# A change to a kernel

A Trainium2 kernel in Tile. Each change is traced through the code before it is run; then its result is given, and at the end why.

## The inputs

From the reference program:

~~~python
D_MODEL = 1024
BATCH = 1
SEQ = 256
DEPTH = 2
GRID_W = 64
CTX_LEN = 256
N_MIXERS = 2
N_A_LAYERS = (DEPTH + 1) // 2
N_B_LAYERS = DEPTH // 2
N_DENSE_LAYERS = (DEPTH + 1) // 2
N_MOE_LAYERS = DEPTH // 2
EPS = 1e-6
NEG_BIG = -1e30
HG_HEADS = 8
HG_DK = 128
HG_DV = D_MODEL // HG_HEADS
HG_FDIM = HG_HEADS * HG_DK
HG_IN_DIM = 3 * HG_FDIM + 2 * D_MODEL
HG_CHUNK = 32
SW_HEADS = 16
SW_KV_HEADS = 4
SW_GROUP = SW_HEADS // SW_KV_HEADS
SW_HEAD_DIM = 64
SW_Q_DIM = SW_HEADS * SW_HEAD_DIM
SW_KV_DIM = SW_KV_HEADS * SW_HEAD_DIM
SW_WINDOW = 128
SW_BLOCK = 128
ROPE_THETA = 10000.0
D_FF = 2816
N_EXPERTS = 8
TOP_K = 2
D_EXPERT = 3584
kernel_name = 'hybrid_hgrn2_swa_moe_diffusion_trunk'
_drawn_inputs = setup_inputs
def setup_inputs(seed: int = 0) -> dict:
    key = jax.random.key(seed)
    ks = jax.random.split(key, 20)
    d = D_MODEL
    nrm = lambda k, shape, s: jax.random.normal(k, shape, jnp.float32) * s
    return {
        'x': nrm(ks[0], (BATCH, SEQ, d), 1.0),
        'c': nrm(ks[1], (BATCH, d), 1.0),
        'ctx': nrm(ks[2], (BATCH, CTX_LEN, d), 1.0),
        'c_ctx': nrm(ks[3], (d,), 1.0),
        'w_mod': nrm(ks[4], (DEPTH, d, 6 * d), 0.5 * d ** -0.5),
        'b_mod': nrm(ks[5], (DEPTH, 6 * d), 0.01),
        'hg_w_in': nrm(ks[6], (N_A_LAYERS, d, HG_IN_DIM), d ** -0.5),
        'hg_lb_logits': nrm(ks[7], (N_A_LAYERS, 2, HG_FDIM), 1.0),
        'hg_norm_w': 1.0 + nrm(ks[8], (N_A_LAYERS, HG_DV), 0.1),
        'hg_w_out': nrm(ks[9], (N_A_LAYERS, d, d), d ** -0.5),
        'sw_w_qkv': nrm(ks[10], (N_B_LAYERS, d, SW_Q_DIM + 2 * SW_KV_DIM), d ** -0.5),
        'sw_q_norm': 1.0 + nrm(ks[11], (N_B_LAYERS, SW_HEAD_DIM), 0.1),
        'sw_k_norm': 1.0 + nrm(ks[12], (N_B_LAYERS, SW_HEAD_DIM), 0.1),
        'sw_sink': nrm(ks[13], (N_B_LAYERS, SW_HEADS), 1.0),
        'sw_w_out': nrm(ks[14], (N_B_LAYERS, SW_Q_DIM, d), SW_Q_DIM ** -0.5),
        'ff_w_gate_up': nrm(ks[15], (N_DENSE_LAYERS, d, 2 * D_FF), d ** -0.5),
        'ff_w_down': nrm(ks[16], (N_DENSE_LAYERS, D_FF, d), D_FF ** -0.5),
        'moe_router': nrm(ks[17], (N_MOE_LAYERS, d, N_EXPERTS), d ** -0.5),
        'moe_w_gate_up': nrm(ks[18], (N_MOE_LAYERS, N_EXPERTS, d, 2 * D_EXPERT), d ** -0.5),
        'moe_w_down': nrm(ks[19], (N_MOE_LAYERS, N_EXPERTS, D_EXPERT, d), D_EXPERT ** -0.5),
    }
def setup_inputs(seed=0):
    import zlib
    import numpy as np
    out = dict(_drawn_inputs(seed))
    spreads = {}
    factors = {'sw_q_norm': 8.0, 'sw_k_norm': 8.0, 'sw_sink': 8.0}
    for name, (base, spread) in spreads.items():
        noise = np.random.default_rng([zlib.crc32(name.encode()), seed]).standard_normal(out[name].shape)
        drawn = base * np.exp(spread * noise) if base else spread * noise
        out[name] = jnp.asarray(drawn.astype(out[name].dtype))
    for name, factor in factors.items():
        out[name] = (out[name] * factor).astype(out[name].dtype)
    return out
~~~

## The kernel

This version passes the check below. Parts that the changes do not touch are left out, as marked.

~~~python
from contextlib import ExitStack, nullcontext
import numpy as np
import concourse.bass as bass
import concourse.tile as tile
from concourse import mybir
F32 = mybir.dt.float32
F32R = mybir.dt.float32r
I32 = mybir.dt.int32
U32 = mybir.dt.uint32
AF = mybir.ActivationFunctionType
ALU = mybir.AluOpType
AX = mybir.AxisListType
PSUM = bass.MemoryType.PSUM
P = 128
D = 1024
KB = D // P
NT = 512
NCTX = 256
EPS = 1e-6
HEADS = 8
LEVELS = (1, 2, 4, 8, 16, 32, 64)
FB = 22
SW_H = 16
NE = 8
DE = 3584
EB = DE // P
EC = DE // 512
BIG = 3.0e38
HALF = (slice(0, NCTX), slice(NCTX, NT))
PE_MOD1 = (10, 11)
DVE_MOD1 = tuple(c for c in range(24) if c // 2 not in PE_MOD1)
def view(ap, off, dims):
    return bass.AP(tensor=ap.tensor, offset=ap.offset + off, ap=[list(ap.ap[0])] + [list(d) for d in dims])
class Trunk:
    def __init__(self, tc, ctx, ins, out):
        self.tc, self.nc, self.ins, self.out, self.ctx = tc, tc.nc, ins, out, ctx
        self.const = ctx.enter_context(tc.tile_pool(name="const", bufs=1))
        self.stream = ctx.enter_context(tc.tile_pool(name="stream", bufs=2))
        self.psum = ctx.enter_context(ExitStack())
        self.resident = ctx.enter_context(ExitStack())
        self.hp, self.xp = (self.pool(ctx, n, "right") for n in ("hp", "xp"))
        self.work = self.pool(self.resident, "work", "right")
        self.slots = {"raw": [(self.stream, 4)], "whi": [(self.stream, 2)], "wlo": [(self.stream, 2)]}
        self.turn = {"raw": 0, "whi": 0, "wlo": 0}
    def pool(self, es, name, side=None):
        return es.enter_context(self.tc.tile_pool(name=name, bufs=1, side=side, reuse_waits="tile"))
    def banks(self, **tags):
        self.psum.close()
        self.ps = self.psum.enter_context(self.tc.tile_pool(name="ps", bufs=1, space=PSUM, reuse_waits="tile"))
        self.tags = tags
    def bank(self, tag):
        return self.ps.tile([P, NT], F32, name="ps_" + tag, tag=tag, bufs=self.tags[tag])
    def more(self, pool, **bufs):
        for tag, n in bufs.items():
            self.slots[tag].append((pool, n))
            self.turn[tag] = 0
    def slot(self, tag, dtype):
        at = self.turn[tag]
        self.turn[tag] = (at + 1) % sum(n for _, n in self.slots[tag])
        for pool, n in self.slots[tag]:
            if at < n:
                if pool is None:
                    return self.x[:, 0].rearrange("p k n -> p (k n)")
                return pool.tile([P, 2048], dtype, name=tag, tag=tag, bufs=n)
            at -= n
    def fewer(self):
        for tag in self.slots:
            self.slots[tag] = self.slots[tag][:1]
            self.turn[tag] = 0
    def raw(self, src, n, pieces=(0,)):
        t = self.slot("raw", F32)
        m = n // len(pieces)
        for i in pieces:
            self.nc.sync.dma_start(t[:, i * m:(i + 1) * m], src[:, i * m:(i + 1) * m])
        return t[:, :n]
    def split_into(self, hi, lo, x, pieces=(0,)):
        m = x.shape[1] // len(pieces)
        for i in pieces:
            at = slice(i * m, (i + 1) * m)
            self.nc.scalar.activation(hi[:, at], x[:, at], AF.Copy)
            self.nc.vector.tensor_tensor(lo[:, at], x[:, at], hi[:, at].bitcast(F32), op=ALU.subtract)
    def weights(self, src, n, pool=None, pieces=(0,), loads=(0,)):
        r = self.raw(src, n, loads)
        if pool:
            hi, lo = (pool.tile([P, 2048], F32R, name=t, tag=t, bufs=2) for t in ("ohi", "olo"))
        else:
            hi, lo = self.slot("whi", F32R), self.slot("wlo", F32R)
        self.split_into(hi[:, :n], lo[:, :n], r, pieces)
        return hi[:, :n], lo[:, :n]
    def mm3(self, out, l, r, first, last):
        mm = self.nc.tensor.matmul
        mm(out, l[0], r[0], start=first, stop=False)
        mm(out, l[0], r[1], start=False, stop=False)
        mm(out, l[1], r[0], start=False, stop=last)
    def keep_warm(self, t, x, n):
        for _ in range(n):
            self.nc.tensor.matmul(t[:, :x.shape[1]], self.ones, x, start=True, stop=True)
    def setup(self):
        nc = self.nc
        c = self.const
        self.ident = c.tile([P, P], F32, name="ident")
        nc.sync.dma_start(self.ident, self.ins["ident"])
        ct = c.tile([P, KB, 2], F32, name="ct")
        nc.sync.dma_start(ct, self.ins["cT"])
        self.x = self.xp.tile([P, 2, KB, 256], F32, name="x")
        for d in range(0, KB, 2):
            nc.sync.dma_start(self.x[:, :, d:d + 2], self.ins["xT"][:, :, d:d + 2])
        self.bmod = c.tile([P, 2, 48], F32, name="bmod")
# ... lines 109 to 111 left out
        self.ones = c.tile([P, P], F32, name="ones")
        nc.vector.memset(self.ones, 1.0)
        self.cs = c.tile([P, KB, 32], F32, name="cs")
        nc.vector.memset(self.cs, 0.0)
        sg = c.tile([P, KB, 2], F32, name="sg")
        nc.scalar.activation(sg, ct, AF.Sigmoid)
        nc.vector.tensor_tensor(self.cs[:, :, 0:2], ct, sg, op=ALU.mult)
        self.warm = c.tile([P, 2], F32, name="warm")
        nc.vector.memset(self.warm, EPS)
        self.sqacc, self.rstd = [None, None], [None, None]
        self.h = [self.hp.tile([P, KB, NT], F32R, name=n) for n in ("hhi", "hlo")]
        self.mod = [c.tile([P, 48, 2], F32, name=f"mod{i}") for i in range(2)]
    def modulation(self, layer, cc, tag="a"):
        nc = self.nc
        part = self.bank(tag)
        for kh in range(2):
            w = self.raw(self.ins["wmod0"][cc - 1, kh] if layer == 0 else self.ins["wmod1"][PE_MOD1.index(cc), kh], 2048).rearrange("p (k n) -> p k n", k=4)
            for j in range(4):
                nc.tensor.matmul(part[32 * j:32 * j + 32, :], self.cs[:, kh * 4 + j, :], w[:, j, :],
                                 start=(kh == 0), stop=(kh == 1), tile_position=(0, 32 * j))
        psb = self.work.tile([P, NT], F32, name="psb", tag="psb", bufs=2)
        nc.scalar.copy(psb, part)
        def finish():
            tr = self.bank(tag)
            for f in range(4):
                nc.tensor.transpose(tr[:, f * P:(f + 1) * P], psb[:, f * P:(f + 1) * P], self.ident)
            m = self.mod[layer][:, cc * 4:cc * 4 + 4, :]
            nc.vector.tensor_reduce(m, tr.rearrange("p (f j m) -> p f m j", f=4, j=4)[:, :, 0:2, :], axis=AX.X, op=ALU.add)
            self.modbias(layer, cc * 4, 4)
        return finish
    def modulation_block(self, d, tag):
# ... lines 143 to 147 left out
        psb = self.work.tile([P, NT], F32, name="psb", tag="psb", bufs=2)[:, :256]
        nc.scalar.copy(psb, part)
        def finish():
            tr = self.bank(tag)[:, :256]
            for f in range(2):
                nc.tensor.transpose(tr[:, f * P:(f + 1) * P], psb[:, f * P:(f + 1) * P], self.ident)
            m = self.mod[0][:, 2 * d:2 * d + 2]
            nc.vector.tensor_reduce(m, tr.rearrange("p (f j m) -> p f m j", f=2, j=4)[:, :, 0:2, :], axis=AX.X, op=ALU.add)
            self.modbias(0, 2 * d, 2)
        return finish
    def modbias(self, layer, f, n):
        m = self.mod[layer][:, f:f + n, :]
        b = self.bmod[:, layer, f:f + n].unsqueeze(2).to_broadcast([P, n, 2])
        self.nc.vector.tensor_tensor(m, m, b, op=ALU.add)
    def modulation1(self, n):
        nc = self.nc
        c = DVE_MOD1[n]
        w = self.raw(self.ins["wmod1t"][n], 2048).rearrange("p (b k) -> p b k", b=2)
        for b in range(2):
            for who in range(2):
                nc.vector.scalar_tensor_tensor(self.junk, w[:, b], 1.0, self.crow[:, who], op0=ALU.mult, op1=ALU.mult,
                                               accum_out=self.mod[1][:, 2 * c + b, who:who + 1])
        self.modbias(1, 2 * c, 2)
    def mcol(self, layer, part, d, who):
        f = 2 * d + part if layer == 0 and part < 2 else part * 8 + d
        return self.mod[layer][:, f, who:who + 1]
    def squares(self, d, s, first=0, last=KB - 1):
        nc = self.nc
        sq = self.norm_tile()
        if d == last:
            self.preload(self.sqacc[s][:, 0:1])
        nc.scalar.activation(sq, self.x[:, s, d], AF.Square)
        if d == first:
            self.sqacc[s] = sq
        else:
            nc.vector.tensor_tensor(self.sqacc[s], self.sqacc[s], sq, op=ALU.add)
    def preload(self, x):
        self.nc.scalar.activation(self.warm[:, 1:2], x, AF.Abs_reciprocal_sqrt)
    def normalizer(self, s):
        ssq = self.bank("c")[:, :256]
        self.nc.tensor.matmul(ssq, self.ones, self.sqacc[s], start=True, stop=True)
        self.rstd[s], ms, tmp = (self.norm_tile() for _ in range(3))
        self.rsqrt(self.rstd[s], ssq, 1.0 / D, ms, tmp)
    def norm_tile(self):
        return self.work.tile([P, 256], F32, name="norm", tag="norm", bufs=6)
    def rsqrt(self, out, x, scale, ms, tmp):
        nc = self.nc
        nc.scalar.activation(out, x, AF.Abs_reciprocal_sqrt, scale=scale, bias=self.warm[:, 0:1])
        nc.vector.tensor_scalar(ms, x, scale, EPS, op0=ALU.mult, op1=ALU.add)
        nc.vector.tensor_tensor(tmp, out, out, op=ALU.mult)
        nc.vector.scalar_tensor_tensor(tmp, tmp, -0.5, ms, op0=ALU.mult, op1=ALU.mult)
        nc.vector.scalar_tensor_tensor(out, tmp, 1.5, out, op0=ALU.add, op1=ALU.mult)
    def modulated(self, layer, part, s, blocks=range(KB)):
        nc = self.nc
        hi, lo = self.h
        for d in blocks:
            u = self.norm_tile()
            scale, shift = self.mcol(layer, part + 1, d, 1 - s), self.mcol(layer, part, d, 1 - s)
            nc.vector.scalar_tensor_tensor(u, self.x[:, s, d], scale, self.rstd[s], op0=ALU.mult, op1=ALU.mult)
            nc.scalar.activation(hi[:, d, HALF[s]], u, AF.Identity, bias=shift)
            nc.vector.scalar_tensor_tensor(lo[:, d, HALF[s]], u, shift, hi[:, d, HALF[s]].bitcast(F32), op0=ALU.add, op1=ALU.subtract)
    def residual(self, layer, part, d, y, s):
        x = self.x[:, s, d]
        self.nc.vector.scalar_tensor_tensor(x, y, self.mcol(layer, part, d, 1 - s), x, op0=ALU.mult, op1=ALU.add)
    def hgrn2(self):
        nc, ins = self.nc, self.ins
        with ExitStack() as es:
# ... lines 215 to 217 left out
            masks = vp.tile([P, 5, 32], mybir.dt.uint8, name="masks")
            normw = vp.tile([P, P], F32, name="normw")
            V, G = [None] * 4, [None] * 4
            def tok_major(src, c):
                acc = [self.bank("a") for _ in range(2)]
                w = [t.rearrange("p (k n) -> p k n", k=KB) for t in self.weights(src[c], 2048)]
                for i in range(4):
                    for k in range(KB):
                        self.mm3(acc[i // 2][:, i % 2 * 256:i % 2 * 256 + 256], [t[:, k, i * P:(i + 1) * P] for t in h],
                                 [t[:, k, :] for t in w], k == 0, k == KB - 1)
                return acc
            def begin():
                with ExitStack() as es_st:
# ... lines 231 to 233 left out
                    rstd, tmp = (st.tile([P, NT], F32, name=n) for n in ("rstd", "tmp"))
                    square = lambda: st.tile([P, NT], F32, name="sq", tag="sq", bufs=5)
# ... lines 236 to 246 left out
                    xn = st.tile([P, KB, NT], F32, name="xn")
                    for s in range(2):
# ... lines 249 to 254 left out
                        nc.vector.tensor_tensor(xn[:, 0, at], self.x[:, s, 0], r, op=ALU.mult)
                    both = lambda t: t.rearrange("p (s n) -> p s n", s=2)
                    va = [self.bank(t) for t in "aabb"]
                    acc = [self.bank("a") for _ in range(3)]
                    cols = lambda d: (slice(d % 2 * 640, d % 2 * 640 + 256), slice(d % 2 * 640 + 256, d % 2 * 640 + 640))
                    def ready(d):
                        nonlocal r, w
# ... lines 262 to 273 left out
                        for at in (wv, wh):
                            nc.scalar.activation(w[0][:, at], r[:, at], AF.Copy)
                            made = (nc.vector if d else nc.gpsimd).tensor_tensor(w[1][:, at], r[:, at], w[0][:, at].bitcast(F32), op=ALU.subtract)
                        if d == 0:
                            nc.vector.tensor_tensor(both(xn[:, 1]), self.x[:, :, 1], both(rstd), op=ALU.mult)
# ... lines 279 to 287 left out
                    for d in range(KB):
                        now = [[t[:, at] for t in w] for at in cols(d)]
                        more = d == 0 or d % 2 == 1 and d < KB - 1
                        if more:
                            finish = self.modulation_block(1, "c") if d == 0 else self.modulation(0, (d + 1) // 2, "c")
                        for i in range(4):
                            self.mm3(va[i][:, :256], [t[:, d, i * P:(i + 1) * P] for t in h], now[0], d == 0, d == KB - 1)
# ... lines 295 to 300 left out
                    V[0] = vp.tile([P, 4, 256], F32, name="V", tag="V", bufs=2)
# ... lines 302 to 307 left out
            def values(c):
                V[c] = vp.tile([P, 4, 256], F32, name="V", tag="V", bufs=2)
                for i, a in enumerate(tok_major(ins["wv"], c)):
                    nc.scalar.copy(V[c][:, 2 * i:2 * i + 2].rearrange("p a b -> p (a b)"), a)
            def out_gate(c):
                G[c] = hw.tile([P, 4, 256], F32, name="G", tag="G", bufs=4)
                for i, a in enumerate(tok_major(ins["wg"], c)):
                    sg = hw.tile([P, NT], F32, name="gsg", tag="sig", bufs=4)
                    nc.scalar.activation(sg, a, AF.Sigmoid)
                    nc.vector.tensor_tensor(sg, a, sg, op=ALU.mult)
                    nc.gpsimd.tensor_tensor(G[c][:, 2 * i:2 * i + 2].rearrange("p a (h v) -> p (a h) v", h=2),
                                            sg.rearrange("p (h v) -> p h v", h=4),
                                            normw.unsqueeze(1).to_broadcast([P, 4, P]), op=ALU.mult)
            def project(hd):
                acc = [self.bank("a") for _ in range(3)]
                for kh in range(2):
                    w = [t.rearrange("p (k n) -> p k n", k=4) for t in self.weights(ins["whead"][hd, kh], 1536)]
                    for k in range(4):
                        kk = kh * 4 + k
                        for j in range(3):
                            self.mm3(acc[j], [t[:, k, j * P:(j + 1) * P] for t in w], [t[:, kk, :] for t in h], kk == 0, kk == KB - 1)
                return acc
            def gates(hd, acc):
                q = hw.tile([P, NT], F32, name="q", tag="q", bufs=2)
                F = hw.tile([P, 2, NT], F32, name="F", tag="F", bufs=1)
                K = hw.tile([P, 2, NT], F32, name="K", tag="K", bufs=2)
                Q = hw.tile([P, 2, NT], F32, name="Q", tag="Q", bufs=2)
                sg = hw.tile([P, NT], F32, name="qsg", tag="sig", bufs=4)
                nc.scalar.activation(sg, acc[0], AF.Sigmoid)
                nc.vector.tensor_tensor(q, acc[0], sg, op=ALU.mult)
                for dr in range(2):
                    z = acc[1 + dr]
                    nc.scalar.activation(F[:, 1 - dr], z, AF.Sigmoid)
                    kg = hw.tile([P, NT], F32, name="ksg", tag="sig", bufs=4)
# ... lines 342 to 347 left out
                kk = hw.tile([P, NT], F32, name="kk", tag="sig", bufs=4)
                nc.gpsimd.tensor_tensor(kk, K[:, 0], K[:, 1], op=ALU.add)
                return q, kk, F, K, Q
            def levels(hd, q, kk, T, K, Q):
                S = hw.tile([P, 4, P], F32, name="S", tag="S", bufs=2)
                near = hw.tile([P, 4, 32], F32, name="near", tag="near", bufs=2)
                def blocks(keys, queries, m):
                    sp = self.bank("b")
                    for i in range(4):
                        for j in range(P // m):
                            nc.tensor.matmul(sp[m * j:m * j + m, i * m:(i + 1) * m], keys[:, i * P + m * j:i * P + m * j + m], queries(i, j),
                                             start=True, stop=True, tile_position=(0, m * j))
                    return sp[:, :4 * m].rearrange("p (i t) -> p i t", i=4)
                nc.scalar.copy(near, blocks(kk, lambda i, j: q[:, i * P + 32 * j:i * P + 32 * j + 32], 32))
                A, O = K[:, 0], K[:, 1]
                for li, b in enumerate(LEVELS):
                    L, nb = NT // b, 256 // b
                    if b < 32:
                        sp = blocks(A, lambda i, j: view(Q, i * P + 32 * j, [[2 * b, 16 // b], [NT + b, 2], [1, b]]), 32)
                    else:
                        sp = blocks(A, lambda i, j: Q[:, 1 - j % 2, i * P + b * (j ^ 1):i * P + b * (j ^ 1) + b], b)
                        for j in range(P // b):
                            nc.scalar.copy(S[b * j:b * j + b, :, b * (j ^ 1):b * (j ^ 1) + b], sp[b * j:b * j + b])
                    T2 = hw.tile([P, 2, L // 2], F32, name=f"T{2 * b}", tag=f"T{2 * b}", bufs=1)
                    with self.tc.issue_after(self.gated):
                        nc.vector.tensor_tensor(T2, view(T, 0, [[L, 2], [2, nb]]), view(T, 1, [[L, 2], [2, nb]]), op=ALU.mult)
                    A2 = hw.tile([P, NT], F32, name="A", tag="A", bufs=2)
                    if b < 64:
# ... lines 376 to 379 left out
                        for off, t in ((0, L + 1), (3 * b, 2)):
                            sd = [[4 * b, h], [1, b]]
                            nc.vector.tensor_tensor(view(A2, off, sd), view(A, off, sd), view(T, t, [[4, h], [0, b]]), op=ALU.mult)
                    else:
                        dd = [[P, 4], [1, 64]]
                        nc.gpsimd.tensor_copy(view(A2, 64, dd), view(O, 64, dd))
# ... lines 386 to 394 left out
                    A, T = A2, T2
                return S, T, (A, O)
            def states(hd, K, T):
                cols = slice(hd % 2 * P, hd % 2 * P + P)
                st = hw.tile([P, 2, 3, P], F32, name="st", tag="st", bufs=2)
                before = [{}, {}]
                for dr, order in ((0, (0, 1, 2, 3)), (1, (1, 0, 3, 2))):
# ... lines 402 to 405 left out
                    kt = hw.tile([P, 3 * P], F32, name="kt", tag="kt", bufs=1)
# ... lines 407 to 410 left out
                    for j in range(3):
                        i = order[j]
                        if j == 0:
                            nc.vector.tensor_copy(st[:, dr, 0], kv[:, :P])
                        else:
                            nc.vector.scalar_tensor_tensor(st[:, dr, j], st[:, dr, j - 1], T[:, 1 - dr, i:i + 1],
                                                           kv[:, j * P:(j + 1) * P], op0=ALU.mult, op1=ALU.add)
                        before[dr][order[j + 1]] = st[:, dr, j]
                return before
            def readout(hd, S, Q, before):
# ... lines 421 to 423 left out
                for i in range(4):
# ... lines 425 to 429 left out
                    for n, (l, r) in enumerate(terms):
                        nc.tensor.matmul(o[:, tok], l, r, start=(n == 0), stop=(n == len(terms) - 1))
                ss = hw.tile([P, 4, 4], F32, name="ss", tag="ss", bufs=2)
                sq = hw.tile([P, NT], F32, name="osq", tag="sig", bufs=4)
# ... lines 434 to 437 left out
                for i in range(4):
                    tok = slice(i * P, (i + 1) * P)
                    nc.vector.scalar_tensor_tensor(g[:, i, cols], o[:, tok], ss[:, 1, i:i + 1], g[:, i, cols], op0=ALU.mult, op1=ALU.mult)
            def turn(hd):
                tp = self.bank("b")
                for i in range(4):
                    nc.tensor.transpose(tp[:, i * P:(i + 1) * P], G[hd // 2][:, i, hd % 2 * P:hd % 2 * P + P], self.ident)
                self.split_into(h[0][:, hd], h[1][:, hd], tp)
            done, late = [], []
            acc = begin()
            lg = vp.tile([P, 2, HEADS], F32, name="lg")
            nc.sync.dma_start(lg, ins["lb"])
            ex = vp.tile([P, 2, HEADS], F32, name="lex")
            lb = vp.tile([P, 2, HEADS], F32, name="lbd")
            om = vp.tile([P, 2, HEADS], F32, name="lom")
# ... lines 453 to 461 left out
            for hd in range(HEADS):
                S, T, K = levels(hd, *g)
                Q = g[4]
# ... lines 465 to 470 left out
                if hd in (1, 3, 6):
                    values(hd // 2 + 1 if hd < 6 else 3)
                if hd == HEADS - 1:
                    for i in range(HEADS - 2):
                        turn(i)
                    done += [self.modulation(0, c) for c in (8, 9)]
                before = states(hd, K, T)
# ... lines 478 to 485 left out
            for i in (HEADS - 2, HEADS - 1):
                turn(i)
    def outproj(self, src, layer, halves, ahead, at, done):
        with ExitStack() as es:
            ow = self.pool(es, "ow") if len(halves) > 1 else None
            w, y = {}, {}
            def take(d, s, ks):
                if d // 2 not in w:
                    w[d // 2] = [t.rearrange("p (k n) -> p k n", k=KB) for t in self.weights(src[d // 2], 2048, ow if d > 3 else None, range(4))]
                if ks[0] == 0:
                    y[d, s] = self.bank("a")[:, :256]
                for k in ks:
                    self.mm3(y[d, s], [t[:, k, d % 2 * P:d % 2 * P + P] for t in w[d // 2]], [t[:, k, at[s]] for t in self.h], k == 0, k == KB - 1)
                if ks[-1] == KB - 1:
                    self.residual(layer, 2, d, y[d, s], s)
                    done(d, s)
            for d, s in ahead:
                take(d, s, range(KB - 2))
            for s in halves:
                for d in range(KB):
                    take(d, s, range(KB - 2, KB) if (d, s) in ahead else range(KB))
                yield s
    def dense(self):
        nc, ins = self.nc, self.ins
        with ExitStack() as es:
# ... lines 511 to 521 left out
            self.crow = fw.tile([P, 2, D], F32, name="crow")
            self.junk = fw.tile([P, D], F32, name="junk")
# ... lines 524 to 527 left out
            def products(gu, w, cols):
                for j in range(2):
                    for k in range(KB):
                        self.mm3(gu[j][:, cols], [t[:, k, j * P:(j + 1) * P] for t in w], [t[:, k, cols] for t in h], k == 0, k == KB - 1)
            def act(gu):
                sg = fw.tile([P, NT], F32, name="sg", tag="sg", bufs=2)
                nc.scalar.activation(sg, gu[0], AF.Silu)
                nc.vector.tensor_tensor(sg, gu[1], sg, op=ALU.mult)
                hi, lo = (fw.tile([P, NT], F32R, name=n, tag=n, bufs=12) for n in ("ahi", "alo"))
                self.split_into(hi, lo, sg)
                return hi, lo
            def chunk(f):
                return [t.rearrange("p (k n) -> p k n", k=KB) for t in self.weights(ins["ffgu"][f], 2048)]
            def down(g, acts):
                for c in range(4):
                    w = [t.rearrange("p (k n) -> p k n", k=KB) for t in self.weights(ins["ffd"][g, c], 2048)]
                    for j in range(2):
                        d = 2 * c + j
                        y = self.bank("a")
                        for k in range(KB):
                            self.mm3(y, [t[:, k, j * P:(j + 1) * P] for t in w], acts[k], k == 0, k == KB - 1)
                        for s in range(2):
                            self.residual(0, 5, d, y[:, HALF[s]], s)
            def last_down(acts):
                nb = len(acts)
                w = {}
                def take(c, s, first, last):
                    for j in range(2):
                        d = 2 * c + j
                        y = self.bank("a")[:, :256]
                        for k in range(nb):
                            self.mm3(y, [t[:, j * P:(j + 1) * P] for t in w[c][k]], [t[:, HALF[s]] for t in acts[k]], k == 0, k == nb - 1)
                        self.residual(0, 5, d, y, s)
                        self.squares(d, s, first, last)
                for c in (2, 3, 0, 1):
                    if c < 2:
                        r = self.raw(ins["ffd"][2, c][:, :nb * 256], nb * 256)
                        w[c] = []
                        for q in range(nb // 2):
                            hi, lo = (fw.tile([P, NT], F32R, name=n, tag=n, bufs=12) for n in ("ahi", "alo"))
                            self.split_into(hi, lo, r[:, q * NT:(q + 1) * NT])
                            w[c] += [(hi[:, :256], lo[:, :256]), (hi[:, 256:], lo[:, 256:])]
                    else:
                        t = self.weights(ins["ffd"][2, c][:, :nb * 256], nb * 256)
                        w[c] = [[u[:, k * 256:(k + 1) * 256] for u in t] for k in range(nb)]
# ... lines 573 to 584 left out
            for f in range(2, FB):
                gu = [self.bank("a") for _ in range(2)]
                products(gu, chunk(f), slice(0, NT))
                acts.append(act(gu))
                if f < 2 + len(DVE_MOD1):
                    self.modulation1(f - 2)
                if f in (7, 15):
# ... lines 592 to 601 left out
    def keys(self, s):
        for b in range(2):
            for k in range(KB):
                self.mm3(self.ka[b][:, HALF[s]], [t[:, k, b * P:(b + 1) * P] for t in self.kv[0]], [t[:, k, HALF[s]] for t in self.h], k == 0, k == KB - 1)
    def values(self, s):
        va = self.bank("a")
        for i in range(2):
            for k in range(KB):
                self.mm3(va[:, i * 256:(i + 1) * 256], [t[:, k, (2 * s + i) * P:(2 * s + i + 1) * P] for t in self.h],
                         [t[:, k, :] for t in self.kv[1]], k == 0, k == KB - 1)
        return va
    def attention(self):
        nc, ins = self.nc, self.ins
        with ExitStack() as es:
            h = self.h
            self.more(self.pool(self.ctx, "early"), raw=5)
            aw = self.pool(es, "aw")
            cst = aw.tile([P, 4, 256], F32, name="cst")
            nc.sync.dma_start(cst, ins["attc"])
# ... lines 621 to 623 left out
            vec = aw.tile([P, 20], F32, name="vec")
            nc.sync.dma_start(vec, ins["attv"])
            qnw, knw, sink = vec[:, 0:1], vec[:, 1:2], vec[:, 4:20]
            nsink = aw.tile([P, 16], F32, name="nsink")
            nc.vector.tensor_scalar(nsink, sink, -1.0, None, op0=ALU.mult)
            def normed(ps, out, w, first):
# ... lines 630 to 632 left out
                nc.scalar.activation(sq, ps, AF.Square)
                turned, rest = raw[:, first * 256:], 2 - first
                rot = self.bank("c")[:, :rest * 256]
                nc.tensor.matmul(rot, perm, turned, start=True, stop=True)
                ss = self.bank("c")
                nc.tensor.matmul(ss, bd, sq, start=True, stop=True)
                cos3, sin3 = (c.unsqueeze(1).to_broadcast([P, rest, 256]) for c in (cos, sin))
                raw3, rot3 = (c.rearrange("p (r n) -> p r n", n=256) for c in (turned, rot))
                nc.gpsimd.tensor_tensor(raw3, raw3, cos3, op=ALU.mult)
                nc.vector.tensor_tensor(out[:, first:], rot3, sin3, op=ALU.mult)
                nc.gpsimd.tensor_tensor(raw3, raw3, out[:, first:], op=ALU.add)
                self.rsqrt(rs, ss, 1.0 / 64, ms, sq)
                nc.vector.tensor_tensor(out, *(c.rearrange("p (r n) -> p r n", n=256) for c in (raw, rs)), op=ALU.mult)
            nat = (slice(0, 64), slice(64, P))
            K = aw.tile([P, 2, 2, NT], F32R, name="K")
            Klo = aw.tile([P, 2, NT], F32R, name="Klo")
            V = aw.tile([P, 4, 256], F32, name="V")
            Q = {}
            short = lambda: aw.tile([P, 2, 256], F32, name="qk", tag="qk", bufs=2)
            self.keys(1)
            for b in range(2):
                k = short()
                normed(self.ka[b], k, knw, 1)
                k = k.rearrange("p a b -> p (a b)")
                for half in range(2):
                    for rows in nat:
                        nc.scalar.activation(K[rows, b, half], k[nat[half]], AF.Copy)
                    nc.vector.tensor_tensor(Klo[nat[half], b], k[nat[half]], K[nat[half], b, half].bitcast(F32), op=ALU.subtract)
            self.va.append(self.values(1))
            for s in range(2):
                nc.scalar.copy(V[:, 2 * s:2 * s + 2].rearrange("p a b -> p (a b)"), self.va[s])
            def queries(c):
                w = [t.rearrange("p (k n) -> p k n", k=KB) for t in self.weights(ins["swq"][c], 2048)]
                acc = self.bank("a")
                for b in range(2):
                    for k in range(KB):
                        self.mm3(acc[:, b * 256:(b + 1) * 256], [t[:, k, b * P:(b + 1) * P] for t in w], [t[:, k, HALF[1]] for t in h], k == 0, k == KB - 1)
                q = short()
                normed(acc, q, qnw, 0)
                Q[c] = aw.tile([P, 2, 2, 256], F32R, name="Q", tag="Q", bufs=2)
                for half in range(2):
                    hi = Q[c][nat[half], :, half]
                    nc.scalar.activation(hi, q[nat[half]], AF.Copy)
                    nc.vector.tensor_tensor(Q[c][nat[1 - half], :, half], q[nat[half]], hi.bitcast(F32), op=ALU.subtract)
            turns = iter(range(1000))
            place = lambda: self.x[:, 0].rearrange("p k n -> p (k n)")[:, next(turns) % 4 * NT:][:, :NT]
            def scores(j, i):
                out = []
                st = aw.tile([P, 5, 2], F32, name="st", tag="st", bufs=4)
                mx, nm, sm, es, rd = (st[:, q] for q in range(5))
                for half in range(2):
                    s = self.bank("a")
                    q = Q[j // 2][:, j % 2, half, i * P:(i + 1) * P]
                    nc.tensor.matmul(s, q, K[:, j // 4, half], start=True, stop=False)
                    nc.tensor.matmul(s, q[nat[half]], Klo[nat[half], j // 4], start=False, stop=True)
                    part = slice(NT - P, NT) if i == 0 else slice(NCTX, NCTX + P)
                    nc.vector.tensor_tensor(s[:, part], s[:, part], cap[i], op=ALU.min)
                    nc.vector.reduce_max(mx[:, half:half + 1], s, axis=AX.X)
                    out.append(s)
                nc.vector.scalar_tensor_tensor(nm, mx, -0.125, nsink[:, 2 * j:2 * j + 2], op0=ALU.mult, op1=ALU.min)
                for half, s in enumerate(out):
                    out[half] = place()
                    nc.scalar.activation(out[half], s, AF.Exp, bias=nm[:, half:half + 1], scale=0.125, accum_out=sm[:, half:half + 1])
                nc.vector.tensor_tensor(es, sink[:, 2 * j:2 * j + 2], nm, op=ALU.add)
                nc.scalar.activation(es, es, AF.Exp)
                nc.vector.tensor_tensor(rd, sm, es, op=ALU.add)
                nc.vector.reciprocal(rd, rd)
                for half, p in enumerate(out):
                    nc.vector.tensor_scalar(p, p, rd[:, half:half + 1], None, op0=ALU.mult)
                return out
            def turned(ps):
                out = []
                for half, p in enumerate(ps):
                    tp = self.bank("b")
                    for t in range(4):
                        nc.tensor.transpose(tp[:, t * P:(t + 1) * P], p[:, t * P:(t + 1) * P], self.ident)
                    pt = aw.tile([P, NT], F32, name="pt", tag="pt", bufs=4)
                    nc.scalar.copy(pt, tp)
                    out.append(pt)
                return out
            ob = [None]
            def mix(j, i, pts):
                if i == 0:
                    ob[0] = self.bank("c")
                for t in range(4):
                    for half in range(2):
                        kv = 2 * (j // 4) + half
                        nc.tensor.matmul(ob[0][64 * half:64 * half + 64, i * P:(i + 1) * P], V[:, t, kv * 64:(kv + 1) * 64],
                                         pts[half][:, t * P:(t + 1) * P], start=(t == 0), stop=(t == 3), tile_position=(0, 64 * half))
                if i == 1:
                    self.split_into(h[0][:, j, HALF[0]], h[1][:, j, HALF[0]], ob[0][:, :256])
            units = [(j, i) for j in range(KB) for i in range(2)]
            soft, turn = {}, {}
            queries(0)
            for n in range(len(units) + 2):
                if n % 4 == 0 and n < 12:
                    queries(n // 4 + 1)
                if n in (2, 6):
                    self.modulation(1, PE_MOD1[n // 4], "b")()
                if n < len(units):
                    soft[n] = scores(*units[n])
                if 0 < n <= len(units):
                    turn[n - 1] = turned(soft.pop(n - 1))
                if n > 1:
                    mix(*units[n - 2], turn.pop(n - 2))
    def row(self, part, tag):
        nc = self.nc
        dg = [self.work.tile([P, NT], F32, name="dg", tag="psb", bufs=2) for _ in range(2)]
        for c in range(2):
            col = self.mod[1][:, part * 8 + 4 * c:part * 8 + 4 * c + 4, 0:1]
            nc.vector.tensor_tensor(dg[c].rearrange("p (k n) -> p k n", k=4), self.ident.unsqueeze(1).to_broadcast([P, 4, P]),
                                    col.to_broadcast([P, 4, P]), op=ALU.mult)
        def finish(out):
            ps = [self.bank(tag) for _ in range(2)]
            for c in range(2):
                nc.tensor.matmul(ps[c], self.ones, dg[c], start=True, stop=True)
            def take():
                for c in range(2):
                    nc.scalar.copy(out[:, c * NT:(c + 1) * NT], ps[c])
            return take
        return finish
    def experts(self):
        nc, tc, ins = self.nc, self.tc, self.ins
        with ExitStack() as es:
            rp = self.pool(self.resident, "rp", "right")
            cst = rp.tile([P, 2, P], F32, name="moec")
            nc.sync.dma_start(cst, ins["moec"][:, :2])
            tri = cst[:, 0]
            lower = rp.tile([P, NE, NE], mybir.dt.uint8, name="lower")
            nc.vector.tensor_copy(lower, cst[:, 1, :64].rearrange("p (a b) -> p a b", a=8))
            rt = rp.tile([P, KB, NE], F32, name="rt")
            nc.sync.dma_start(rt, ins["router"])
            ew = self.pool(es, "ew")
            iota = ew.tile([P, P], F32, name="iota")
# ... lines 767 to 770 left out
            acc = ew.tile([P, 2, D], F32, name="acc")
            rs = rp.tile([P, 2, KB, NE], F32, name="rs")
            for n, part in enumerate((4, 3)):
                nc.vector.tensor_tensor(rs[:, n], rt, self.mod[1][:, part * 8:part * 8 + 8, 0:1].to_broadcast([P, KB, NE]), op=ALU.mult)
            sr = rp.tile([P, NE], F32, name="sr")
# ... lines 776 to 778 left out
            base = rp.tile([P, NE], F32, name="base")
            nc.vector.tensor_copy(base, ps[:, :NE])
            lg = [self.bank("c"), self.bank("c")]
            ssq = rp.tile([P, 2, 4], F32, name="ssq")
# ... lines 783 to 804 left out
            rstd = ew.tile([P, 2], F32, name="rstd")
            small = rp.tile([P, 3, 2], F32, name="small")
            nc.vector.tensor_reduce(small[:, 0], ssq, axis=AX.X, op=ALU.add)
            self.rsqrt(rstd, small[:, 0], 1.0 / D, small[:, 1], small[:, 2])
            part = lambda t, c, i: t[:, i, 4 * c:4 * c + 4]
            ax = lambda c, i: acc[:, i, c * NT:(c + 1) * NT].rearrange("p (d n) -> p d n", d=4)
            def high(c, i):
                nc.scalar.activation(part(th, c, i), ax(c, i), AF.Copy, scale=rstd[:, i:i + 1])
            def low(c, i):
                nc.vector.scalar_tensor_tensor(part(tl, c, i), ax(c, i), rstd[:, i:i + 1], part(th, c, i).bitcast(F32), op0=ALU.mult, op1=ALU.subtract)
            for i in range(2):
                high(0, i)
            u = self.work.tile([P, NT], F32, name="yn", tag="psb", bufs=2).rearrange("p (d n) -> p d n", d=4)
# ... lines 818 to 820 left out
            logit = ew.tile([P, 2, NE], F32, name="logit")
# ... lines 822 to 825 left out
            cmp = rp.tile(sh, F32, name="cmp")
            ge = rp.tile(sh, F32, name="ge")
            rank = ew.tile([P, 2, NE], F32, name="rank")
# ... lines 829 to 832 left out
            sel = ew.tile([P, 3, 2, NE], F32, name="sel")
# ... lines 834 to 840 left out
            slot = ew.tile([P, 2, 2, NE], F32, name="slot")
# ... lines 842 to 844 left out
            def weigh():
                for r in range(2):
                    nc.vector.tensor_scalar(sel[:, r], rank, float(r), None, op0=ALU.is_equal)
                top = ew.tile([P, 4, 2], F32, name="top")
                pick = ew.tile([P, 2, NE], F32, name="pick")
# ... lines 850 to 852 left out
                mx = ew.tile([P, 2], F32, name="mx")
# ... lines 854 to 865 left out
                most = ew.tile([P, 2 * NE + 1], F32, name="most")
# ... lines 867 to 869 left out
                nc.vector.tensor_copy(mosti, most[:, 2 * NE:])
            turns = iter(range(1000))
            def spare():
                at = D + next(turns) % 2 * NT
                return rest[:, at:at + NT]
            self.resident.close()
            ex = self.pool(es, "ex")
            def onehot(e, over):
                hot = ew.tile([P, 2, P], F32R, name="hot", tag="hot", bufs=1)
                for i in range(2):
                    made = nc.vector.tensor_scalar(hot[:, i], iota, slot[:, over, i, e:e + 1], None, op0=ALU.is_equal)
                return hot, made.ins
            def gather(hot, e):
                xe = [t[:, :, e % 2 * P:e % 2 * P + P] for t in self.h]
                for c in range(4):
# ... lines 885 to 889 left out
                    if c % 2 == 0:
                        room = spare().rearrange("p (c k n) -> p c k n", c=2, k=2)
                    u = room[:, c % 2]
                    for k in range(2):
# ... lines 894 to 899 left out
                hotT = ex.tile([P, 2 * P], F32R, name="hotT", tag="hotT", bufs=2)
                nc.scalar.activation(hotT, tp[:, :2 * P], AF.Copy)
                return xe, hotT
            def first():
                hot, routed = onehot(0, 0)
                with tc.issue_after(routed):
                    for i in range(2):
                        high(1, i)
                        low(1, i)
                    early.append(self.weights(ins["moegu"][0, 0, 0, 1], 2048, pieces=range(4)))
                return gather(hot, 0), early
            def up(e, c, xe, early=()):
                gu = [self.bank("a") for _ in range(2)]
                for j in range(2):
                    for kh in range(2):
                        at = range(4) if (e, c, j) == (NE - 1, EC - 1, 1) else (0,)
                        if early and not j:
                            w = early[kh]
                        else:
                            with tc.issue_after(self.gathered) if early else nullcontext():
                                w = self.weights(ins["moegu"][e, c, j, kh], 2048, pieces=at, loads=at)
                        w = [t.rearrange("p (k n) -> p k n", k=4) for t in w]
                        for k in range(4):
                            kk = kh * 4 + k
                            self.mm3(gu[j], [t[:, kk] for t in xe], [t[:, k, :] for t in w], kk == 0, kk == KB - 1)
                sg = spare()
                nc.scalar.activation(sg, gu[0], AF.Silu)
                self.mark = nc.vector.tensor_tensor(sg, gu[1], sg, op=ALU.mult).ins
                return sg
            def turned(sg):
                t = self.bank("c")
                for k in range(4):
                    nc.tensor.transpose(t[:, k * P:(k + 1) * P], sg[:, k * P:(k + 1) * P], self.ident)
                hi = ex.tile([P, NT], F32R, name="eahi", tag="eahi", bufs=4)
                lo = ex.tile([P, NT], F32R, name="ealo", tag="ealo", bufs=4)
                self.split_into(hi, lo, t)
                return hi, lo
            def down(e, c, act, y, qs):
                for q in qs:
                    at = (0, 2, 1, 3) if e == NE - 1 and c >= EC - 2 else (0,)
                    w = [t.rearrange("p (k n) -> p k n", k=2) for t in self.weights(ins["moed"][e, c, q], 2048, pieces=at, loads=at)]
                    for n in range(2):
                        for k in range(2):
                            f = 2 * q + k
                            self.mm3(y[n], [t[:, f * P:(f + 1) * P] for t in act], [t[:, k, n * NT:(n + 1) * NT] for t in w],
                                     c == 0 and f == 0, c == EC - 1 and f == 3)
            def finished(y):
                out = []
                for n in range(2):
                    yg = spare()
                    nc.vector.tensor_tensor(yg, y[n], gf[:, n * NT:(n + 1) * NT], op=ALU.mult)
                    hi, lo = (ex.tile([P, NT], F32R, name=t, tag=t, bufs=4) for t in ("eahi", "ealo"))
                    self.split_into(hi, lo, yg)
                    out.append((hi, lo))
                return out
            def scatter(e, hotT, ys):
                for n, (hi, lo) in enumerate(ys):
                    cols = slice(n * NT, (n + 1) * NT)
                    for i in range(2):
                        o = self.bank("a")
                        nc.tensor.matmul(o, hotT[:, i * P:(i + 1) * P], hi, start=True, stop=False)
                        nc.tensor.matmul(o, hotT[:, i * P:(i + 1) * P], lo, start=False, stop=True)
                        nc.vector.scalar_tensor_tensor(acc[:, i, cols], o, gate[:, i, e:e + 1], acc[:, i, cols], op0=ALU.mult, op1=ALU.add)
                        if e == NE - 1:
                            nc.sync.dma_start(self.out[0, i * P:(i + 1) * P, cols], acc[:, i, cols])
            def run(over, ready, early=()):
                work = [(e, c) for e in range(NE) for c in range(EC)]
                left, y, due = None, None, None
                for e, c in work + [(NE, 0)]:
                    if c == 0:
                        now, ready = ready, None
                    act = up(e, c, now[0], early if (e, c) == (0, 0) else ()) if e < NE else None
                    if act is not None and not left:
                        act = turned(act)
                    if (e, c) == (0, 0) and not over:
                        with tc.issue_after(self.mark):
# ... lines 976 to 979 left out
                    if left:
# ... lines 981 to 984 left out
                        if e < NE:
                            act = turned(act)
                        down(pe, pc, pact, y, (1,))
                        if pc == EC - 1:
# ... lines 989 to 994 left out
            gate, mosti = ew.tile([P, 2, NE], F32, name="gate"), ew.tile([P, 1], I32, name="mosti")
# ... lines 996 to 999 left out
    def run(self):
        self.setup()
        self.hgrn2()
        self.dense()
        self.attention()
        self.experts()
def layout(inp):
    f = lambda n: np.asarray(inp[n], np.float32) if np.asarray(inp[n]).dtype == np.float32 else np.asarray(inp[n])
    ca = np.ascontiguousarray
    a = {}
# ... lines 1010 to 1015 left out
    a["wmod0f"] = ca(wm[:, :, :, :4].reshape(KB, P, 2, 2, P).transpose(2, 1, 0, 3, 4)).reshape(2, P, 2048)
    a["wmod1"] = ca(f("w_mod")[1].reshape(2, 4, P, 12, 512)[:, :, :, PE_MOD1].transpose(3, 0, 2, 1, 4)).reshape(len(PE_MOD1), 2, P, 2048)
    a["wmod1t"] = ca(f("w_mod")[1].reshape(D, 24, 2, P)[:, DVE_MOD1].transpose(1, 3, 2, 0)).reshape(len(DVE_MOD1), P, 2048)
    a["crow"] = ca(np.stack([f("c")[0], f("c_ctx")]))
    bm = f("b_mod").reshape(2, 48, P)
# ... lines 1021 to 1048 left out
    vec[:, 0] = np.tile(f("sw_q_norm")[0], 2)
    vec[:, 1] = np.tile(f("sw_k_norm")[0], 2)
# ... lines 1051 to 1056 left out
    ang = np.tile(np.concatenate([row, row, col, col], 1), (1, 2)).T
    attc = np.zeros((P, 4, 256), np.float32)
    attc[:, 0], attc[:, 1] = np.cos(ang), np.sin(ang)
    for r in range(P):
        first = r % 32 < 16
        attc[r + 16 if first else r - 16, 2, r] = -1.0 if first else 1.0
    attc[:, 2, P:] = (s[:, None] // 64 == s[None] // 64)
    attc[:, 3, :P] = np.where(s[None] <= s[:, None], BIG, -1e30)
# ... lines 1065 to 1077 left out
def kernel(**inputs):
    import concourse.bacc as bacc
    from concourse.bass_utils import run_bass_kernel_spmd
    nc = bacc.Bacc("TRN2", target_bir_lowering=False, num_devices=1)
    arrays = layout(inputs)
    ins = {n: nc.dram_tensor(n, a.shape, mybir.dt.from_np(a.dtype), kind="ExternalInput").ap() for n, a in arrays.items()}
    out = nc.dram_tensor("out", (1, 256, D), F32, kind="ExternalOutput").ap()
    with tile.TileContext(nc) as tc, ExitStack() as ctx:
        Trunk(tc, ctx, ins, out).run()
    r = run_bass_kernel_spmd(nc, [arrays], core_ids=[0])
    return r.results[0]["out"]
~~~

## The check

Each version is built for the chip and then run in the instruction-level simulator with its race detector on. The run must end, and the outputs must be finite and agree with the reference within bounds. A version can fail by a data race, a semaphore race, a deadlock, NaN or inf, wrong values, a read of memory that it has not written, or a refusal by the build. The simulator fills memory that was never written with NaN and refuses most reads of bytes that still belong to an earlier tile. Tile gives a tile its slot at its first write; tiles of one tag take their slots in the order in which the code first writes them, while other ready work may be reordered; a deadlock over slots is found when the kernel is built.

## Change 1, to the kernel above

~~~diff
--- before.py
+++ after.py
@@ -675,7 +675,10 @@
                     nc.scalar.activation(hi, q[nat[half]], AF.Copy)
                     nc.vector.tensor_tensor(Q[c][nat[1 - half], :, half], q[nat[half]], hi.bitcast(F32), op=ALU.subtract)
             turns = iter(range(1000))
-            place = lambda: self.x[:, 0].rearrange("p k n -> p (k n)")[:, next(turns) % 4 * NT:][:, :NT]
+            spare = self.x[:, 0].rearrange("p k n -> p (k n)")
+            def place():
+                n = next(turns) % 6
+                return spare[:, n * NT:(n + 1) * NT] if n < 4 else self.work.tile([P, NT], F32, name="p", tag="psb", bufs=2)
             def scores(j, i):
                 out = []
                 st = aw.tile([P, 5, 2], F32, name="st", tag="st", bufs=4)
@@ -724,17 +727,17 @@
             units = [(j, i) for j in range(KB) for i in range(2)]
             soft, turn = {}, {}
             queries(0)
-            for n in range(len(units) + 2):
+            for n in range(len(units) + 3):
                 if n % 4 == 0 and n < 12:
                     queries(n // 4 + 1)
                 if n in (2, 6):
                     self.modulation(1, PE_MOD1[n // 4], "b")()
                 if n < len(units):
                     soft[n] = scores(*units[n])
-                if 0 < n <= len(units):
-                    turn[n - 1] = turned(soft.pop(n - 1))
-                if n > 1:
-                    mix(*units[n - 2], turn.pop(n - 2))
+                if 1 < n < len(units) + 2:
+                    turn[n - 2] = turned(soft.pop(n - 2))
+                if n > 2:
+                    mix(*units[n - 3], turn.pop(n - 3))
     def row(self, part, tag):
         nc = self.nc
         dg = [self.work.tile([P, NT], F32, name="dg", tag="psb", bufs=2) for _ in range(2)]
~~~

### Trace

**Step 1. The hunks.**
- Hunk 1: `place` no longer cycles over four 512-column pieces of `self.x[:, 0]`. It cycles over six places: four of `x` for `n < 4`, and for `n` of 4 or 5 a new tile of `self.work`, tag `psb`, bufs=2, shape [128, 512] F32.
- Hunk 2a: the loop runs to `len(units) + 3`, so n = 0..18.
- Hunk 2b: `turned` now takes unit n-2 for 2 ≤ n ≤ 17.
- Hunk 2c: `mix` now takes unit n-3 for n ≥ 3. Touched are `soft`, `turn`, tag `pt` (bufs=4), PSUM tags `b` and `c`, and `ob`.

**Step 2. Loop bounds.** There are 16 units. Of `scores`, `turned` and `mix`, at n=0 and n=1 only `scores(0)` and `scores(1)` run. At n=2, `scores(2)` and `turned(0)` run. At n=3, `scores(3)`, `turned(1)` and `mix(0)` run. At n=16, `turned(14)` and `mix(13)`; at n=17, `turned(15)` and `mix(14)`; at n=18, `mix(15)` with no `turned`, since 18 < 18 is false. Every pop finds its key and no unit is lost.

**Step 3. Are the `x` places reused too early?** `scores` calls `place()` twice, so unit k takes turns 2k and 2k+1. Unit 0 has places 0,1; unit 1 has 2,3; unit 2 has 4,5; unit 3 has 0,1 again. The Exp of unit 3 is written at n=3, while unit 0's transposes were issued at n=2. The write comes after the last read in the code, and Tile tracks that WAR dependency. `spare[:, n * NT:(n + 1) * NT]` ends at 2048 for n=3, which is the width of `x[:, 0]` (8 × 256). These places hold.

**Step 4. Are the new operands legal?** The new tile is SBUF F32 [128, 512]. ScalarE writes it with Exp, VectorE scales it in place, and TensorE reads its 128-column pieces in the transposes. All three may access SBUF as used. The Exp covers all 512 columns before the first read, so nothing unwritten is read. Tag `psb` already has tiles of this size, so the pool does not grow.

**Step 5. The `pt` tiles.** `turned` makes two per unit. At n the pair of unit n-2 is written while the pair of unit n-3 waits for `mix` later in the same trip. That is four tiles against bufs=4. The pair before was read by `mix(n-4)` in the previous trip, so it can be released.

**Step 6. The open `c` bank.** `mix` opens `ob[0]` at i == 0 and closes it at i == 1. Unit 0 is mixed at n=3 and unit 1 at n=4, so `queries(2)` at n=4 now falls between them, and `queries(3)` at n=8 falls between units 4 and 5. Within `normed`, `rot` and `ss` are taken from tag `c` while `ob[0]` is live. The `rot` tile ends with `tensor_tensor(out[:, first:], rot3, ...)`, which does not need `ss`, so two banks of `c` taken from a free pool suffice. The `banks(...)` call with the count is in a part left out, so this stays unsettled and carries no weight.

**Step 7. Who else uses tag `psb` in this loop?** `modulation` does: `psb = self.work.tile([P, NT], F32, name="psb", tag="psb", bufs=2)`, filled by `nc.scalar.copy(psb, part)`. It is called at n=2 and n=6 by `self.modulation(1, PE_MOD1[n // 4], "b")()`, ahead of `scores(n)`. The two slots are thus shared between modulation and the probabilities of units 2, 5, 8, 11 and 14.

**Step 8. Trip n=2.** Modulation's `psb` takes slot A. `finish` transposes it at once, before `scores(2)` in the code. Unit 2's first `p` takes slot B, and its second takes A once those transposes are done. Nothing later is needed for that release, so trip 2 goes through. Unit 2 is transposed at n=4.

**Step 9. Trips n=5 to 7.** At n=5, `scores(5)` draws turns 10 and 11; mod 6 these are 4 and 5, so both slots of `psb` go to p(5,0) and p(5,1). Unit 2's tiles were read at n=4, so this is granted. At n=5, `turned` takes unit 3. At n=6 modulation runs for column 11 while unit 5 is still in `soft`. Its copy into `psb` needs a slot. Both are held until the last accessors of p(5,0) or p(5,1) finish, and those are the transposes in `turned(5)`, which the code issues at n = 5 + 2 = 7. Before the change `turned(5)` was also at n=6 but after modulation; then the probabilities lay in `x`, so tag `psb` was free.

**Step 10. Can the scheduler run `turned(5)` first and free the slot?** Other ready work may move ahead, so this needs a test. `turned(5)` writes `tp = self.bank("b")`. Modulation at n=6 was called with tag `"b"`: `part` is written by the matmuls, then `finish` takes `tr = self.bank(tag)`, whose first write is a transpose of `psb`. Tiles of one tag are first written in the order of the code, so `tr` (n=6) precedes `tp` of `turned(4)` (n=6) and both `tp` of `turned(5)` (n=7). More banks under `b` would not change that order. The chain is therefore:
- the copy into `psb` waits for a slot held by p(5,0) or p(5,1);
- that slot is released only after a transpose of `turned(5)` into its `tp`;
- that `tp` cannot be first written before `tr`;
- `tr` is first written by the transpose that reads `psb`.

The cycle closes. It depends on no timing, as every link is a data dependency, a slot release or the order of one tag.

**Step 11. Could one of the two slots be free early?** Both p(5,0) and p(5,1) are written at n=5, and tag order places them ahead of modulation's `psb`. Each is last read by its own `tp` transposes at n=7. Neither can be released sooner, and bufs=2 leaves no third slot.

**Step 12. Remaining places.** `Q` has bufs=2: `queries(2)` at n=4 follows `scores(3)`, the last reader of Q[0], so it is untouched. The `mix` writes go to `HALF[0]` of `h` while `queries` reads `HALF[1]`, so they are disjoint. `row` takes `psb` tiles for `dg` too; its call is not printed, and the earlier cycle does not depend on it.

**Step 13. Weighing.** The arithmetic of the pipeline and the `x` places are sound, and the open `c` bank is only a possible trouble. The certain fault is the two-slot tag `psb` at n=6: modulation wants a slot that unit 5 gives up only after work ordered behind modulation's own `tr` in tag `b`. The forecast is a deadlock over slots, found when the kernel is built.

Verdict before the run: it deadlocks (chance of passing: 4 in 100).

### Result

The version deadlocked.

~~~text
DeadlockException: Deadlock detected!
Tile psb_8394 (needed by I-8395, InstTensorCopy from kernel.py::133) is waiting for a slot of tag 'psb' (without tag= or offset=, a tile's tag is its name) of pool 'work' (bufs=2); all of that tag's slots are held by p_8348, p_8350.
Tile raw_9743 (needed by I-9744, InstDMACopy from kernel.py::74) is waiting for a slot of tag 'raw' (without tag= or offset=, a tile's tag is its name) of pool 'stream' (bufs=4); all of that tag's slots are held by raw_9491, raw_9509, raw_9567, raw_9585.
Tile ps_a_8614 (needed by I-8615, InstMatmult from kernel.py::689) is waiting for a slot of tag 'a' of pool 'ps' (bufs=4); all of that tag's slots are held by ps_a_8448, ps_a_8453, ps_a_8568, ps_a_8573.
Tile whi_9247 (needed by I-9249, InstActivation from kernel.py::80) is waiting for a slot of tag 'whi' (without tag= or offset=, a tile's tag is its name) of pool 'stream' (bufs=2); all of that tag's slots are held by whi_9019, whi_9069.
Tile raw_9643 (needed by I-9644, InstDMACopy from kernel.py::74) is waiting for a slot of tag 'raw' (without tag= or offset=, a tile's tag is its name) of pool 'early' (bufs=5); all of that tag's slots are held by raw_8546, raw_9169, raw_9245, raw_9603, raw_9621.
If the tiles on a line above must be live at the same time, raise bufs= for their tag or give some of them another tag.
  line 1088, in kernel: with tile.TileContext(nc) as tc, ExitStack() as ctx:
~~~

## Trying a fix

Steps 9 to 11 found it: psb_8394 is the modulation copy of n=6, and p_8348 and p_8350 are unit 5's two probability tiles. Modulation can run where both slots can drain; at n=5, ahead of scores(5), unit 2's tiles were already transposed at n=4.

~~~diff
--- before.py
+++ after.py
@@ -731,5 +731,5 @@
                 if n % 4 == 0 and n < 12:
                     queries(n // 4 + 1)
-                if n in (2, 6):
+                if n in (2, 5):
                     self.modulation(1, PE_MOD1[n // 4], "b")()
                 if n < len(units):
~~~

At n=5 the copy into psb waits only for turned(2), whose b tiles precede modulation's. Unit 5 then waits for transposes already issued. 5 // 4 is still 1, so column group 11 is kept, and the order of raw loads is unchanged. No space is added. The remaining risk is the c bank open across queries(2) and queries(3); rot can drain before ss, so even two banks should do. Chance of passing: 90 in 100.

The patched version passed the check.

The pass confirms that the second modulation call at n=5 finds a `psb` slot that can drain; the patched version was not run on a chip. It cures the fault with no slot added, and all six places and the longer pipeline stay. The call moves one trip earlier. "Waits only for turned(2)" is true of the slot; `nc.scalar.copy(psb, part)` also waits for the matmuls into `part`.

## Why change 1 failed

The deciding rule comes from the check's description: tiles of one tag are first written in the order of the code. Under tag `b` it puts `tr` ahead of the banks of `turned(5)`, which alone can release unit 5's two tiles. In the original kernel the same modulation call was safe because the probabilities lay in `self.x` and held no slot of `psb`.

On a chip. The build stops while the instructions are being ordered, so no program exists and nothing reaches a chip.

The trace in hindsight. The forecast before the run was right, by the right cause. Steps 9 to 11 decided it, and they hold: both slots are with unit 5 at modulation's second call, the cycle closes through tag `b`, and there is no third slot. Step 9's comparison holds too: the earlier loop also ran `turned(5)` in trip 6, after modulation.

Step 6 left open whether tag `c` has enough banks with `ob[0]` open, because the `banks` call is left out. The patched version keeps `queries(2)` and `queries(3)` between the two halves of a `mix` pair, and it passed.

Step 10 did not follow the delay of `turned(4)` further: it also blocks unit 7's places 2 and 3, which are unit 4's. That likely explains two of the four held `a` banks in the message; the other two are likely unit 8's, whose probabilities need `psb` slots behind modulation's.

To carry over. When a stage's tiles move onto a tag that another routine uses inside the loop, or a software pipeline with such tiles is deepened, count the live tiles at each call of that routine. Then check whether the releasing reader must first write a tile of another tag behind one that the routine writes.
